# A change to a kernel

A Trainium2 kernel in raw Bass. Each change is traced through the code before it is run; then its result is given, and at the end why.

## The inputs

From the reference program:

~~~python
D_MODEL = 1024
BATCH = 1
SEQ = 512
DEPTH = 2
N_EVEN = (DEPTH + 1) // 2
N_ODD = DEPTH // 2
A_HEADS = 8
HEAD_DIM = 64
A_WIDTH = A_HEADS * HEAD_DIM
ATTN_BLOCK = 128
B_WIDTH = D_MODEL // 2
B_BLOCKS = 8
B_BLOCK_DIM = B_WIDTH // B_BLOCKS
CONV_WIDTH = 4
RG_C = 8.0
IN_AB = 3 * A_WIDTH + A_HEADS + 2 * B_WIDTH
C_WIDTH = 2 * D_MODEL
C_GROUPS = 8
C_GROUP_DIM = C_WIDTH // C_GROUPS
C_CHUNK = 128
MEM_LEN = 256
X_HEADS = 4
X_HEAD_DIM = D_MODEL // X_HEADS
N_GROUPS = 4
EXPERTS_PER_GROUP = 8
N_EXPERTS = N_GROUPS * EXPERTS_PER_GROUP
TOP_K = 2
D_EXPERT = D_MODEL // 2
EPS = 1e-6
kernel_name = "hybrid_fox_rglru_gmlp_hmoe"
~~~

The reference program's inputs, by name, type and shape:

~~~text
x: float32 [1, 512, 1024]
mem: float32 [1, 256, 1024]
norm_mix: float32 [2, 1024]
norm_cross: float32 [2, 1024]
norm_mem: float32 [2, 1024]
norm_ffn: float32 [2, 1024]
ab_w_in: float32 [1, 1024, 2568]
ab_f_bias: float32 [1, 8]
ab_q_gain: float32 [1, 64]
ab_k_gain: float32 [1, 64]
ab_conv_w: float32 [1, 4, 512]
ab_conv_b: float32 [1, 512]
ab_wa: float32 [1, 8, 64, 64]
ab_ba: float32 [1, 512]
ab_wx: float32 [1, 8, 64, 64]
ab_bx: float32 [1, 512]
ab_lambda: float32 [1, 512]
ab_w_out: float32 [1, 1024, 1024]
c_w_in: float32 [1, 1024, 4096]
c_b_in: float32 [1, 4096]
c_v_gain: float32 [1, 2048]
c_w_s: float32 [1, 8, 128, 128]
c_b_s: float32 [1, 8, 128]
c_w_out: float32 [1, 2048, 1024]
x_wq: float32 [2, 1024, 1024]
x_wkv: float32 [2, 1024, 2048]
x_wo: float32 [2, 1024, 1024]
x_q_gain: float32 [2, 256]
x_k_gain: float32 [2, 256]
moe_wg: float32 [2, 1024, 4]
moe_bg: float32 [2, 4]
moe_we: float32 [2, 1024, 32]
moe_be: float32 [2, 32]
moe_w_gate: float32 [2, 32, 1024, 512]
moe_w_up: float32 [2, 32, 1024, 512]
moe_w_down: float32 [2, 32, 512, 1024]
~~~

## The kernel

This version passes the check below. Parts that the changes do not touch are left out, as marked.

~~~python
from contextlib import ExitStack
import concourse.bass as bass
from concourse import mybir
F32 = mybir.dt.float32
F32R = mybir.dt.float32r
U32 = mybir.dt.uint32
I32 = mybir.dt.int32
ACT = mybir.ActivationFunctionType
ALU = mybir.AluOpType
AX = mybir.AxisListType
P = 128
D = 1024
KD = D // P
T = 512
TM = T // P
MEM = 256
MM = MEM // P
# ... lines 18 to 23 left out
X_HEADS, X_DIM = 4, 256
# ... lines 25 to 59 left out
def dense_plan():
    plan, unit = {}, 0
    for layer in range(LAYERS):
        dense = ([("in", 10), ("out", 4)] if layer % 2 == 0 else [("cin", 16), ("cout", 8)])
        for name, units in dense + [("kv", 6), ("xq", 4), ("kv3", 2), ("xo", 4)]:
# ... lines 65 to 98 left out
def first_step(name, layer, c):
    return STEP0["kv3", layer] if (name, c) == ("kv", 3) else STEP0[name, layer] + steps_of(name) * c
def round_plan():
    names, half = [], {}
    for l in range(LAYERS):
        names += [("nmix", l, m) for m in range(TM)]
        if l % 2 == 0:
# ... lines 106 to 112 left out
            names += [("out", l, 1)] + [("nmem", l, m) for m in range(MM)]
            half.update({("out", l, 1): 0, ("nmem", l, 0): 1, ("nmem", l, 1): 1})
        else:
            names += [("cin", l, 0), ("rrow", l, 0)] + [("cin", l, c) for c in range(1, 8)]
            names += [("mix", l, 0), ("cout", l, 0), ("cout", l, 1)] + [("nmem", l, m) for m in range(MM)]
# ... lines 118 to 120 left out
        names += [("kv", l, 0), ("ncross", l, 0), ("kv", l, 1), ("ncross", l, 1), ("kv", l, 2), ("ncross", l, 2), ("ncross", l, 3)]
        names += [("xq", l, 0), ("xkT", l, 0), ("xkT", l, 1), ("xq", l, 1)]
        names += [("kv", l, 3)]
        half.update({("nmix", l, m): l for m in range(TM)})
        half.update({("ncross", l, m): 0 if m == 1 else 1 for m in range(TM)})
        half.update({("kv", l, 0): 1, ("kv", l, 1): 0, ("kv", l, 2): 1, ("xkT", l, 0): 1, ("xkT", l, 1): 1})
        names += [("xo", l, c) for c in range(2)]
        half.update({("xq", l, 0): 0, ("xq", l, 1): 1, ("kv", l, 3): 0, ("xo", l, 0): 0, ("xo", l, 1): 1})
# ... lines 129 to 137 left out
    return {name: i for i, name in enumerate(names)}, half, nth
# ... lines 139 to 141 left out
DENSE = ("in", "out", "cin", "cout", "kv", "xq", "xo")
# ... lines 143 to 148 left out
GAIN_OF = {"in": "mix", "cin": "mix", "kv": "mem", "kv3": "mem", "xq": "cross"}
PACK = {}
PACKED = 0
for _name, _parts, _shape in (("fbias", A_HEADS, (1,)), ("qg", A_DIM, (1,)), ("kg", A_DIM, (1,)),
                              ("convw", P, (4, CONV)), ("convb", P, (4,)), ("bab", P, (4,)), ("bxb", P, (4,)),
                              ("lam", P, (4,)), ("xqg", P, (LAYERS, 2)), ("xkg", P, (LAYERS, 2)),
# ... lines 155 to 161 left out
def program(nc, A, out):
    ctx = ExitStack()
    with ctx:
# ... lines 165 to 171 left out
        def sb(name, shape, dt=F32, over=None, skip=0):
            if over is None:
                off = at[0]
                at[0] += -(-width(shape) // 32) * 32
            else:
                off = spot[over][0] + skip
                assert skip + width(shape) <= spot[over][1], (name, over)
            spot[name] = (off, width(shape))
            return nc.alloc_sbuf_tensor_at(name, shape, dt, offset=off)
        def sem(name):
            return ctx.enter_context(nc.semaphore(name))
        x = sb("x", [P, TM, D])
        ring = sb("ring", [P, RING, UNIT])
        split_buf = sb("split_buf", [P, 2 * STAGE * 512])
        wh = sb("wh", [P, STAGE, 512], F32R, over="split_buf")
        wl = sb("wl", [P, STAGE, 512], F32R, over="split_buf", skip=STAGE * 2048)
        slot6 = sb("slot6", [P, UNIT], over="split_buf")
        acts = sb("acts", [P, 8192])
        ah = sb("ah", [P, KD, T], F32R, over="acts")
        al = sb("al", [P, KD, T], F32R, over="acts", skip=16384)
        nat = sb("nat", [P, 2, D])
        slot7 = sb("slot7", [P, UNIT], over="nat")
        gain = sb("gain", [P, 2, D])
        slot8 = sb("slot8", [P, UNIT], over="gain")
        ident = sb("ident", [P, P])
        before = sb("before", [P, P], F32R)
        ones = sb("ones", [P, P], F32R)
        causal = sb("causal", [P, P], F32R)
        identr = sb("identr", [P, P], F32R)
        ckey = sb("ckey", [P, TM * A_HEADS])
        iota = sb("iota", [P, SLOTS])
        ids = sb("ids", [P, EXPERTS])
        fold = sb("fold", [2 * ROUTES, ROUTES])
        halfp = sb("halfp", [P, 32])
        columns_of = sb("columns_of", [P, 8])
        onecol, slot_no = columns_of[:, 0:1], columns_of[:, 1:3]
        wcol = columns_of[:, 4:6]
# ... lines 209 to 222 left out
        extra = sb("extra", [P, 16384])
        small = sb("small", [P, PACKED])
        assert at[0] <= nc.sbuf_usable_end, (at[0], nc.sbuf_usable_end)
        junk = sb("junk", [P, D], over="work")
        prob = sb("prob", [P, 4, MEM], over="work")
# ... lines 228 to 237 left out
        xqg, xkg, gcol, ub, vg, rbias = sm("xqg"), sm("xkg"), sm("gcol"), sm("ub"), sm("vg"), sm("rbias")
# ... lines 239 to 248 left out
        E = 1024
# ... lines 250 to 259 left out
        pt2 = sb("pt2", [P, PT_COLS], over="nat")
        pt3 = sb("pt3", [P, PT_COLS], over="extra", skip=56 * E)
        negcr = sb("negcr", [P, T], F32R, over="nat", skip=5 * E)
# ... lines 263 to 265 left out
        qn = sb("qn", [P, TM, A_W], over="nat")
        xcT = sb("xcT", [P, 4, T], over="gain")
        iT = sb("iT", [P, 4, T], over="extra", skip=16 * E)
        aT = sb("aT", [P, 4, T], over="gain")
# ... lines 270 to 275 left out
        v1 = sb("v1", [P, TM, C_W], over="extra", skip=0)
        uT = sb("uT", [P, 16, T], over="extra", skip=32 * E)
        gh = sb("gh", [P, 16, T], F32R, over="acts")
        gl = sb("gl", [P, 16, T], F32R, over="extra", skip=32 * E)
        vbias = sb("vbias", [P, 2048], over="nat")
        wsT = sb("wsT", [P, C_GROUPS, P], over="wblk")
        wsn = sb("wsn", [P, C_GROUPS, P], over="extra", skip=28 * 1024)
        bs = sb("bs", [P, C_GROUPS, P], over="work", skip=4096)
        gt = sb("gt", [P, 2, T], over="work")
        vjunk = sb("vjunk", [P, T], over="extra", skip=36 * E)
        mem = sb("mem", [P, MM, D], over="nat")
        mem_junk = sb("mem_junk", [P, D], over="wblk")
# ... lines 288 to 296 stand in the diff
        gmax = sb("gmax", [P, TM], over="extra", skip=21 * E)
        gbest = sb("gbest", [P, TM, 4], over="extra", skip=21 * E + 128)
        gcode = sb("gcode", [P, TM, 4], over="extra", skip=21 * E + 256)
        gtop = sb("gtop", [P, TM], over="extra", skip=21 * E + 384)
        ge = sb("ge", [P, TM, 4], over="extra", skip=21 * E + 448)
        gee = sb("gee", [P, TM, 4], over="extra", skip=21 * E + 512)
        gw = sb("gw", [P, TM, 1], over="extra", skip=21 * E + 576)
        goff = sb("goff", [P, TM, 4], over="extra", skip=21 * E + 640)
        em8 = sb("em8", [P, TM, 8], over="extra", skip=21 * E + 832)
        ei8 = sb("ei8", [P, TM, 8], U32, over="extra", skip=22 * E)
        w01 = sb("w01", [P, TM, 2], over="extra", skip=22 * E + 128)
        ed = sb("ed", [P, TM, 1], over="extra", skip=22 * E + 192)
# ... lines 309 to 321 left out
        yh = sb("yh", [P, D], F32R, over="acts", skip=0)
        yl = sb("yl", [P, D], F32R, over="acts", skip=4 * E)
# ... lines 324 to 334 left out
        tabw = sb("tabw", [P, EXPERTS, TM, 4], F32R, over="nat")
# ... lines 336 to 341 left out
        xnl = sb("xnl", [P, TM, D], F32R, over="extra", skip=32 * E)
        xnh = sb("xnh", [P, TM, D], F32R, over="extra", skip=48 * E)
        ps = ctx.enter_context(nc.psum_tensor("ps", [P, 8, 512], F32))
# ... lines 345 to 349 left out
        consts_ready = sem("consts_ready")
        params = sem("params_loaded")
        x_loaded = [sem(f"x_loaded{m}") for m in range(TM)]
        squares = sem("squares")
        norm_rstd = sem("norm_rstd")
        var_ready, rstd_ready = sem("var_ready"), sem("rstd_ready")
        hi_ready = sem("hi_ready")
        sq_ready, sq_used = sem("sq_ready"), sem("sq_used")
        heads_ready = sem("heads_ready")
        res_added = sem("res_added")
        out_stored = sem("out_stored")
        S = {n: sem(n) for n in (
# ... lines 362 to 368 stand in the diff
            "h_ready hT_done hT_ready yh_ready y_split mixed y_added half_down half_mixed half_out"
        ).split()}
        over_full = [sem(f"over_full{l}") for l in range(LAYERS)]
        over_step = [sem(f"over_step{l}") for l in range(LAYERS)]
        chain, achain, pchain = sem("dve_chain"), sem("act_chain"), sem("pool_chain")
        settled = sem("settled")
        block = ctx.enter_context(nc.Block())
        x_in = A["x"].rearrange("b (m p) d -> p (b m) d", p=P)
        x_out = out.rearrange("b (m p) d -> p (b m) d", p=P)
        mem_in = A["mem"].rearrange("b (m p) d -> p (b m) d", p=P)
        IN_COL = [0, A_W, 3 * A_W + A_HEADS, 2 * A_W, 3 * A_W + A_HEADS + B_W]
        def kcols(w, c0, n):
            return w[:, c0:c0 + n].rearrange("(k p) n -> p k n", p=P)
        def dense_unit(name, l, u):
            if name == "cout":
                c, part = divmod(u, 4)
                return kcols(A["c_w_out"][0], 512 * c, 512)[:, 4 * part:4 * part + 4], 512
            c = u // 2
            w, col = {"in": (A["ab_w_in"][0], IN_COL[c % 5]),
                      "out": (A["ab_w_out"][0], 512 * c),
                      "cin": (A["c_w_in"][0], 512 * ((c + 4) % 8)),
                      "kv": (A["x_wkv"][l], 512 * c),
# ... lines 391 to 397 left out
        def expert_unit(l, q, j):
            stage, p = divmod(j, 2)
# ... lines 400 to 423 left out
        def thin_view(part):
            return thin_w[:, 0:KD * 2 * ROUTES].rearrange("p (k n) -> p k n", n=2 * ROUTES)[:, :, part * ROUTES:(part + 1) * ROUTES]
        def by_row(v):
            return v.rearrange("p (c k) -> p k c", k=KD)
        def half_by_row(v, c):
            return by_row(v)[:, :, 64 * c:64 * (c + 1)]
        def half_row(v, c):
            return v.rearrange("p (k c) -> p k c", k=KD)[:, :, 64 * c:64 * (c + 1)]
        def after(eng, s, n):
            if not isinstance(n, int) or n > 0:
                eng.wait_ge(s, n)
        def nats_upto(kind, l):
            done = NORMS[:NORMS.index((kind, l)) + 1]
            return sum(MM if k == "mem" else TM for k, _ in done)
        def settle(eng):
            eng.sem_inc(settled, 1)
        def first_bank(name):
            return 4 * HALF[name] + (TURN_BANK[name[:2]][name[2]] if name[:2] in TURN_BANK else 0)
        def round_done(eng, name):
            if name[0] in DENSE:
                eng.wait_ge(w_used, first_step(*name) + steps_of(name[0]))
            else:
                eng.wait_ge(acc_done, PLAIN[name] + 1)
            return first_bank(name)
        def took(name):
            return taken[HALF[name]]
        def wait_taken(eng, name):
            eng.wait_ge(taken[HALF[name]], NTH[name] + 1)
# ... lines 452 to 457 left out
        def gain_of_step(t):
            for (name, l), t0 in STEP0.items():
                if t0 <= t < t0 + STEPS * PLAN[name, l][1]:
                    if name not in GAIN_OF:
                        return None
                    at_ = (KINDS.index(GAIN_OF[name]) * LAYERS + l) * KD + (t - t0) % KD
# ... lines 464 to 477 left out
        def split_lo(dve, pos, upto):
            for t in range(pos, upto):
# ... lines 480 to 482 left out
                if g is None:
                    dve.tensor_tensor(wl[:, t % STAGE, :], ring[:, SLOT[unit], 512 * s:512 * (s + 1)],
                                      wh[:, t % STAGE, :].bitcast(F32), ALU.subtract).then_inc(wl_ready, 1)
                else:
                    dve.scalar_tensor_tensor(out=wl[:, t % STAGE, :], in0=ring[:, SLOT[unit], 512 * s:512 * (s + 1)], scalar=g,
                                             in1=wh[:, t % STAGE, :].bitcast(F32), op0=ALU.mult, op1=ALU.subtract)\
                       .then_inc(wl_ready, 1)
            return max(pos, upto)
        def unit_of_step(t):
            for key, t0 in STEP0.items():
                if t0 <= t < t0 + STEPS * PLAN[key][1]:
                    return PLAN[key][0] + (t - t0) // STEPS, (t - t0) % STEPS
            raise AssertionError(t)
        N_STEPS = _steps
        items_x = [(h, i) for h in range(X_HEADS) for i in range(TM)]
        N_ITEMS = len(items_x)
        SCORES, SCORE_BANK, PT_BANK, Q_BANK, O_BANK = 3, (2, 0, 1), (4, 7), (2, 3, 2, 3, 3, 3, 3, 3), 5
# ... lines 500 to 508 left out
        @block.sync
        def _(sp):
            def free_slot(unit, l):
                user = USED_BY[unit]
                if user is not None:
                    dense, moe = units_before(user + 1)
                    if dense > units_before(user)[0]:
                        sp.wait_ge(wl_ready, STEPS * dense)
                    else:
                        sp.wait_ge(stage_used, (moe + 1) // 2)
                elif SLOT[unit] == RING:
                    sp.wait_ge(w_used, STEPS * units_before(unit)[0])
# ... lines 521 to 528 stand in the diff
                    sp.wait_ge(S["o_done"], X_HEADS * (l + 1))
                elif SLOT[unit] in (RING + 5, RING + 6, ONCE):
                    if SLOT[unit] == RING + 6:
                        sp.wait_ge(w_used, STEPS * units_before(unit)[0])
                    sp.wait_ge(acc_done, PLAIN["route", l, 0] + 1)
            def load_dense(name, l, u):
                free_slot(u, l)
                src, cols = dense_unit(name, l, u - PLAN[name, l][0])
                sp.dma_start(slot(u, cols), src).then_inc(ring_full[SLOT[u]], 16)
            sp.dma_start(x[:, 0, :], x_in[:, 0, :]).then_inc(x_loaded[0], 16)
            load_dense("in", 0, 0)
            for m in range(1, TM):
                sp.dma_start(x[:, m, :], x_in[:, m, :]).then_inc(x_loaded[m], 16)
            for (name, l), (u0, n) in PLAN.items():
# ... lines 543 to 546 left out
                for q in range(PAIRS):
                    for j in range(2 * STAGES):
# ... lines 549 to 551 left out
                        if SLOT[u] == RING + 6:
                            n = UNIT // cols // 2
                            for part, half in enumerate(slot_halves(u, cols)):
                                sp.dma_start(half, src[:, n * part:n * (part + 1)]).then_inc(ring_full[SLOT[u]], 16)
                        else:
                            sp.dma_start(slot(u, cols), src).then_inc(ring_full[SLOT[u]], 16)
                if l + 1 < LAYERS:
                    load_dense("cin", l + 1, PLAN["cin", l + 1][0])
                sp.wait_ge(S["tab_ready"], l + 1)
                n = sp.value_load(mosti[0:1, 0:1], min_val=0, max_val=T)
                with sp.If(n > CAP):
                    with sp.Fori(1, PASSES) as c:
                        with sp.If(n > c * CAP):
                            sp.wait_ge(stage_used, STAGES * PAIRS * (l + 1))
                            with sp.Fori(0, PAIRS) as e:
                                for part, k in enumerate((0, 10, 12)):
                                    sp.wait_ge(over_step[l], c * (OVER * PAIRS) + e * OVER + (1 - OVER * PAIRS + k))
                                    for j in range(4):
                                        src, cols = expert_unit(l, e, 4 * part + j)
                                        sp.dma_start(slot(u0 + OVER_AT[j], cols), src).then_inc(over_full[l], 16)
                            sp.wait_ge(over_step[l], c * (OVER * PAIRS) + 1)
                            settle(sp)
                        sp.nop()
                sp.nop()
            for m in range(TM):
                sp.wait_ge(S["half_out"], TM * (LAYERS - 1) + m + 1)
                sp.dma_start(x_out[:, m, 0:512], x[:, m, 0:512]).then_inc(out_stored, 16)
            sp.wait_ge(out_stored, 2 * 16 * TM)
        @block.tensor
        def _(pe):
# ... lines 582 to 585 left out
            def dense(name, l, c, hi, lo, flip=False, rows=TM, ready=None, between={}, k0=0, lead=None):
                b = begin((name, l, c))
                steps = steps_of(name)
                t0 = first_step(name, l, c)
                def step(k, tiles):
                    for m in tiles:
                        for i, (w, a) in enumerate(((wh, hi), (wl, hi), (wh, lo))):
                            flags = dict(start=(k == 0 and i == 0), stop=(k == steps - 1 and i == 2))
                            if flip:
                                mm = pe.matmul(ps[:, b + m, 0:T], w[:, (t0 + k) % STAGE, m * P:(m + 1) * P],
                                               a[:, k, :], **flags)
                            else:
                                mm = pe.matmul(ps[:, b + m, :], a[:, (k + k0) % steps, m * P:(m + 1) * P],
                                               w[:, (t0 + k) % STAGE, :], **flags)
                    return mm
                if lead:
                    for m in range(rows):
                        for k in range(STAGE):
                            lead(m, k)
                            pe.wait_ge(wl_ready, t0 + k + 1)
# ... lines 606 to 608 left out
                for k in range(STAGE if lead else 0, steps):
                    if k in between:
                        between[k]()
                    pe.wait_ge(wl_ready, t0 + k + 1)
# ... lines 613 to 656 left out
            def thin_f(l):
                b = begin(("f", l, 0))
                pe.wait_ge(S["small_lo"], 1)
                for k in range(KD):
                    for i, (part, a) in enumerate(((0, ah), (1, ah), (0, al))):
# ... lines 662 to 730 left out
            def fox(l):
# ... lines 732 to 747 left out
                def tops(r):
                    def run():
                        b = begin(("top", l, r))
                        if r == 0:
                            wait_taken(pe, ("kT", l, 0))
                            pe.wait_ge(S["c_rows"], 1)
                        g, tiles = TOPS[r]
                        for t, i in enumerate(tiles):
# ... lines 756 to 759 left out
                        for t, i in enumerate(tiles):
# ... lines 761 to 774 left out
                def scores(u):
                    g, j = FOX_UNITS[u]
                    n = T - j * P
                    if u >= 2:
                        pe.wait_ge(S["fe_done"], 2 * (u - 1))
# ... lines 780 to 786 left out
                    mm.then_inc(S["fs_done"], 1)
                def values(u):
                    g, j = FOX_UNITS[u]
                    pe.wait_ge(S["fe_done"], 2 * (u + 1))
                    if j == 0 and g >= 2:
                        pe.wait_ge(S["fo_copied"], g - 1)
# ... lines 793 to 798 left out
                    if j == TM - 1:
                        mm.then_inc(S["fo_done"], 1)
# ... lines 801 to 825 left out
                dense("out", l, 0, ah, al, k0=4,
                      ready=lambda k: pe.wait_ge(S["rec_lo"], k + 1) if k < 4 else pe.wait_ge(S["fo_lo"], k - 3))
                pe.wait_ge(S["fo_copied"], A_PAIRS)
                dense("out", l, 1, ah, al, k0=4, between={5: lambda: norm_T("nmem", l, range(MM))})
            def gmlp(l):
# ... lines 831 to 861 left out
                dense("cout", l, 1, gh, gl, between={6: lambda: norm_T("nmem", l, range(MM))})
            def cross(l):
                nc = lambda m: lambda: norm_T("ncross", l, [m])
                dense("kv", l, 0, mh, ml, rows=MM)
                dense("kv", l, 1, mh, ml, rows=MM, between={2: nc(0)})
                dense("kv", l, 2, mh, ml, rows=MM, between={2: nc(1), 6: nc(2)})
                n0 = (2 if l == 0 else 6)
                def k_turn(r):
                    def run():
                        pe.wait_ge(heads_ready, n0 + 2)
                        b = begin(("xkT", l, r))
                        for j in range(4):
                            for m in range(MM):
                                mm = pe.transpose(ps[:, b + j, m * P:(m + 1) * P],
                                                  xkn[:, m, (4 * r + j) * P:(4 * r + j + 1) * P], ident[:, :])
                        mm.then_inc(acc_done, 1)
                    return run
                dense("xq", l, 0, ah, al, lead=tile_ready("ncross", l, {(1, 0): 3}), between={4: k_turn(0), 6: k_turn(1)})
                dense("xq", l, 1, ah, al)
                t0, h0, q0 = N_ITEMS * l, X_HEADS * l, KD * l
# ... lines 882 to 900 stand in the diff
                    if n >= 2:
                        pe.wait_ge(S["pt_copied"], t0 + n - 1)
                    for j in range(MM):
                        mm = pe.transpose(ps[:, PT_BANK[n % 2], j * P:(j + 1) * P], prob[:, n % 4, j * P:(j + 1) * P],
                                          ident[:, :])
                    mm.then_inc(S["pt_done"], 1)
                def values(h):
                    pe.wait_ge(S["pt_copied"], t0 + TM * (h + 1))
                    if h:
                        pe.wait_ge(S["o_copied"], 2 * (h0 + h))
                    for half in range(2):
                        for j in range(MM):
                            mm = pe.matmul(ps[:, O_BANK + half, :],
                                           xv[:, j, h * X_DIM + half * P:h * X_DIM + (half + 1) * P], ptX[h % 2][:, j, :],
                                           start=(j == 0), stop=(j == MM - 1))
                    mm.then_inc(S["o_done"], 1)
# ... lines 917 to 921 left out
                dense("kv", l, 3, mh, ml, rows=MM, between={1: turns(0, 1), 5: turns(2, 3)})
                scores(0)
                half_taken(pe, ("xo", l, 0), 0)
                for n in range(1, SCORES):
                    scores(n)
                half_taken(pe, ("xo", l, 0), 1)
                for n in range(N_ITEMS):
                    if n + SCORES < N_ITEMS:
                        scores(n + SCORES)
                    if n + 1 < N_ITEMS:
# ... lines 932 to 936 left out
                def heads_out(h):
                    return lambda: pe.wait_ge(S["o_copied"], 2 * (h0 + h + 1))
                def first():
                    pe.wait_ge(S["p_done"], t0 + N_ITEMS)
                    heads_out(0)()
                def last_values():
                    values(X_HEADS - 1)
                    heads_out(1)()
                dense("xo", l, 0, ah, al, between={0: first, 1: lambda: transposes(N_ITEMS - 1), 2: last_values, 4: heads_out(2),
                                                   6: heads_out(3)})
                dense("xo", l, 1, ah, al, between={5: lambda: first_turns(l)})
            def gather(b, bank, block):
                n = filled(b)
                for kk in range(2):
                    k = 2 * block + kk
                    for m in range(TM):
                        for i, a in enumerate((xnh, xnl)):
                            mm = pe.matmul(by_expert(ps[:, bank, kk * 256:(kk + 1) * 256], n), a[:, m, k * P:(k + 1) * P],
# ... lines 955 to 966 left out
            def mix_half(q, m, bank, half):
                for i, a in enumerate((yh, yl)):
# ... lines 969 to 1001 left out
            def experts(l):
# ... lines 1003 to 1021 left out
                def first_gathers():
                    pe.wait_ge(S["xn_hi"], 2 * TM * (l + 1))
                    def add_half(a, low, m, block):
                        bank = FIRST_BANKS[block]
                        for kk in range(2):
                            k = 2 * block + kk
                            mm = pe.matmul(ps[:, bank, kk * 256:(kk + 1) * 256], a[:, m, k * P:(k + 1) * P],
                                           oh[:, 0, m, :], start=(m == 0 and not low and kk == 0),
                                           stop=(m == TM - 1 and low and kk == 1))
# ... lines 1031 to 1085 left out
                def last_mix(q):
                    pe.wait_ge(S["selT_ready"], q0 + q + 1)
                    pe.wait_ge(S["y_added"], 4 * (q0 + q))
                    for half in range(2):
                        pe.wait_ge(S["y_split"], 2 * (q0 + q) + half + 1)
                        for m in range(TM):
                            for i, a in enumerate((yh, yl)):
# ... lines 1093 to 1135 left out
                with pe.If(n > CAP):
                    pe.wait_ge(S["y_added"], TM * PAIRS * (l + 1))
                    with pe.Fori(1, PASSES) as c:
                        with pe.If(n > c * CAP):
                            with pe.Fori(0, PAIRS) as e:
# ... lines 1141 to 1144 left out
                                for k in range(KD):
                                    for m in range(TM):
                                        for i, a in enumerate((xnh, xnl)):
# ... lines 1148 to 1192 left out
        def _(act):
            pos = [0]
            links = [0]
            def link(ins):
                links[0] += 1
                ins.then_inc(achain, 1)
                act.wait_ge(achain, links[0])
            def split(key, c, between=None):
                first = first_step(*key, c)
                for s in sorted(between or {}):
                    pos[0] = split_hi(act, pos[0], first + s)
                    between[s]()
                pos[0] = split_hi(act, pos[0], first + steps_of(key[0]))
# ... lines 1206 to 1208 left out
            def tile_square(kind, src, m, throwaway):
# ... lines 1210 to 1212 left out
                act.activation(throwaway[:, :], src[:, m, :], ACT.Square, scale=float(D) ** -0.5,
# ... lines 1214 to 1230 left out
            def mem_squares(l):
                act.wait_ge(S["mem_loaded"], 16 * (l + 1))
                for m in range(MM):
# ... lines 1234 to 1242 left out
            def copy_out(name, dst, tiles, kind):
                b = round_done(act, name)
                act.wait_ge(norm_rstd, nats_upto(kind, name[1]))
                for m in tiles:
                    kw = dict(scale=rnorm[:, KINDS.index(kind), m:m + 1])
                    ins = act.activation(dst(m), ps[:, b + m, :], ACT.Copy, **kw)
                    if m == tiles[-1] and m == (MM if name[0] == "kv" else TM) - 1:
                        ins.then_inc(took(name), 1)
            def fox(l, square):
# ... lines 1252 to 1272 left out
                def q_out():
# ... lines 1274 to 1277 left out
                    act.wait_ge(S["rows_clear"], 1)
                    act.activation(negcr[0:A_HEADS, :], negc[:, :], ACT.Copy).then_inc(S["c_rows"], 1)
# ... lines 1280 to 1288 left out
                split(("in", l), 3, {0: q_round, 1: q_out, 3: k_copy})
# ... lines 1290 to 1293 left out
                act.wait_ge(S["rows_clear"], 2)
# ... lines 1295 to 1299 left out
                for g, (dst, bias) in enumerate(((xbT, bab), (iT, bxb))):
# ... lines 1301 to 1316 left out
                def exps(u):
                    g, j = FOX_UNITS[u]
                    act.wait_ge(S["fs_done"], u + 1)
                    if j == 0 and g >= 2:
                        act.wait_ge(S["fo_done"], g - 1)
                    for e in range(2):
                        h = j * A_HEADS + 2 * g + e
                        act.activation(fox_pt(g, e, j), ps[:, fox_scores(u) + e, 0:T - j * P], ACT.Exp,
                                       bias=ckey[:, h:h + 1]).then_inc(S["fe_done"], 1)
                def output_hi(g):
                    act.wait_ge(S["fo_copied"], g + 1)
                    act.activation(ah[:, g, :], ov[:, g % 2, :], ACT.Copy).then_inc(S["fo_hi"], 1)
                def rec_his():
                    act.wait_ge(S["fo_done"], A_PAIRS - 1)
# ... lines 1331 to 1343 left out
                for m in range(MM):
                    tile_hi(("nmem", l, m), mh, m, KD)
            def gmlp(l, square):
# ... lines 1347 to 1379 left out
                split(("cout", l), 1, {10 + m: (lambda m=m: tile_hi(("nmem", l, m), mh, m, KD)) for m in range(MM)})
            def cross(l):
                split(("kv", l), 0, {3 + 2 * m: (lambda m=m: x_square(2 * l, m)) for m in range(TM - 1)})
                nc_hi = lambda m: lambda: tile_hi(("ncross", l, m), ah, m, KD)
                split(("kv", l), 1, {1: lambda: x_square(2 * l, TM - 1), 4: lambda: head_squares(("kv", l, 0), MM, X_DIM), 7: nc_hi(0)})
                split(("kv", l), 2, {4: lambda: head_squares(("kv", l, 1), MM, X_DIM), 7: nc_hi(1)})
                split_next()
                copy_out(("kv", l, 2), lambda m: xv[:, m, 0:512], range(MM), "mem")
# ... lines 1388 to 1391 left out
                t0, h0, q0 = N_ITEMS * l, X_HEADS * l, KD * l
                def turned(j):
                    act.wait_ge(S["q_turned"], q0 + j + 1)
                    act.activation(xqT[:, j, :], ps[:, Q_BANK[j], :], ACT.Copy, scale=xqg[:, l, j % 2:j % 2 + 1])\
                       .then_inc(S["q_out"], 1)
# ... lines 1397 to 1402 left out
                split(("kv", l), 3, {3: squares(0, 1), 4: squares(2, 3), 5: turns(0, 1), 7: turns(2, 3)})
                split_next(STAGE - 1)
                copy_out(("kv", l, 3), lambda m: xv[:, m, 512:1024], range(MM), "mem")
                split_next(1)
                def exps(n):
                    act.wait_ge(S["mx_done"], t0 + n + 1)
                    if n >= 4:
                        act.wait_ge(S["pt_done"], t0 + n - 3)
                    act.activation(prob[:, n % 4, :], ps[:, SCORE_BANK[n % SCORES], 0:MEM], ACT.Exp, bias=nmax[:, n:n + 1],
                                   accum_out=rsum[:, n:n + 1]).then_inc(S["p_done"], 1)
                def copies(n):
                    h, i = items_x[n]
                    act.wait_ge(S["pt_done"], t0 + n + 1)
                    if h >= 2:
                        act.wait_ge(S["o_done"], h0 + h - 1)
                    act.activation(ptX[h % 2][:, :, i * P:(i + 1) * P],
                                   ps[:, PT_BANK[n % 2], 0:MEM].rearrange("p (j n) -> p j n", n=P),
                                   ACT.Copy).then_inc(S["pt_copied"], 1)
                def output_hi(h, part):
                    act.wait_ge(S["o_done"], h0 + h + 1)
                    act.activation(ah[:, 2 * h + part, :], ps[:, O_BANK + part, :], ACT.Copy).then_inc(S["o_hi"], 1)
                def last_hi():
                    for part in range(2):
                        output_hi(X_HEADS - 1, part)
                for n in range(2):
                    exps(n)
                for n in range(N_ITEMS):
                    if n + 2 < N_ITEMS:
# ... lines 1431 to 1439 left out
                def square(c, m):
                    after(act, S["half_squares"], n + TM * c + m)
                    act.activation(half_junk[:, :], x[:, m, 512 * c:512 * (c + 1)], ACT.Square, scale=float(D) ** -0.5,
# ... lines 1443 to 1477 left out
            def experts(l):
# ... lines 1479 to 1481 left out
                if l + 1 < LAYERS:
                    act.wait_ge(S["ws_turned"], 1)
                    for j, bank in enumerate(WS_BANKS):
# ... lines 1485 to 1490 left out
                def gathered(b, block, bank):
                    act.wait_ge(S["x_gathered"], 4 * (b0 + b) + block + 1)
                    for kk in range(2):
                        k = 2 * block + kk
                        n = filled(b)
                        ins = act.activation(by_expert(xg[:, b % 2, k, :], n), by_expert(ps[:, bank, kk * 256:(kk + 1) * 256], n),
# ... lines 1497 to 1552 left out
            for i, kind in enumerate(KINDS):
# ... lines 1554 to 1572 left out
        def _(dve):
            pos = [0]
            links = [0]
            def link(ins):
                links[0] += 1
                ins.then_inc(chain, 1)
                dve.wait_ge(chain, links[0])
            def split(key, c, between=None):
                first = first_step(*key, c)
                for s in sorted(between or {}):
                    pos[0] = split_lo(dve, pos[0], first + s)
                    between[s]()
                pos[0] = split_lo(dve, pos[0], first + steps_of(key[0]))
# ... lines 1586 to 1598 left out
            def tile_lo(name, hi, lo, m, kts):
# ... lines 1600 to 1603 left out
                dve.tensor_tensor(lo[:, 0:kts, m * P:(m + 1) * P], src,
                                  hi[:, 0:kts, m * P:(m + 1) * P].bitcast(F32), ALU.subtract).then_inc(took(name), 1)
# ... lines 1606 to 1641 left out
            def fox(l):
# ... lines 1643 to 1646 left out
                dve.tensor_tensor(thin_view(1)[:, :, 0:A_HEADS], wsmall[:, :, 0:A_HEADS],
                                  thin_view(0)[:, :, 0:A_HEADS].bitcast(F32), ALU.subtract).then_inc(S["small_lo"], 1)
# ... lines 1649 to 1654 left out
                link(dve.tensor_scalar(xqg[:, :, :], xqg[:, :, :], float(X_DIM) ** -0.5, None, ALU.mult))
# ... lines 1656 to 1669 left out
                def f_sums():
                    dve.wait_ge(S["f_ln"], 2)
                    link(dve.tensor_tensor(zf[:, :], zf[:, :], ef[:, :], ALU.subtract))
                    dve.tensor_tensor_scan(negc[:, :], onecol[0:A_HEADS, :].to_broadcast([A_HEADS, T]), zf[:, :], 0.0,
                                           ALU.mult, ALU.subtract).then_inc(S["negc_ready"], 1)
                    link(dve.tensor_tensor(spl[:, :], lam2[:, :], spl[:, :], ALU.subtract))
# ... lines 1676 to 1688 left out
                def maxima(r):
                    g, tiles = TOPS[r]
                    b = round_done(dve, ("top", l, r))
                    for t, i in enumerate(tiles):
# ... lines 1693 to 1758 left out
                def output(g):
                    dve.wait_ge(S["fo_done"], g + 1)
                    after(dve, S["fo_copied"], g)
                    dve.reciprocal(osum[:, :], ps[:, fox_out(g) + 1, :]).then_inc(S["fo_ready"], 1)
                    dve.wait_ge(S["fo_ready"], g + 1)
                    after(dve, S["fo_hi"], g - 1)
                    after(dve, S["fo_lo"], g - 1)
                    dve.tensor_tensor(ov[:, g % 2, :], ps[:, fox_out(g), :], osum[:, :], ALU.mult).then_inc(S["fo_copied"], 1)
                def output_lo(g):
                    dve.wait_ge(S["fo_copied"], g + 1)
                    dve.wait_ge(S["fo_hi"], g + 1)
                    dve.tensor_tensor(al[:, g, :], ov[:, g % 2, :], ah[:, g, :].bitcast(F32),
                                      ALU.subtract).then_inc(S["fo_lo"], 1)
# ... lines 1772 to 1783 left out
                for m in range(4):
                    dve.wait_ge(S["rec_hi"], m + 1)
                    dve.tensor_tensor(al[:, 4 + m, :], gbT[:, m, :], ah[:, 4 + m, :].bitcast(F32),
                                      ALU.subtract).then_inc(S["rec_lo"], 1)
# ... lines 1788 to 1792 left out
                for m in range(MM):
                    tile_lo(("nmem", l, m), mh, ml, m, KD)
            def gmlp(l):
# ... lines 1796 to 1848 left out
                def gated(*kts):
                    def run():
                        for kt in kts:
                            r, j = divmod(kt, 2)
# ... lines 1853 to 1869 left out
                between = {10 + m: (lambda m=m: tile_lo(("nmem", l, m), mh, ml, m, KD)) for m in range(MM)}
                between[3] = lambda: residual(("cout", l, 0), 512, False)
                split(("cout", l), 1, between)
            def cross(l):
                last = ("out", l, 1, 512) if l % 2 == 0 else ("cout", l, 1, 512)
                args = (MM, 2, X_DIM)
                xkh = lambda c: lambda: head_scales(("kv", l, c), *args, lambda m: xkn[:, m, 512 * c:512 * (c + 1)])
                split(("kv", l), 0, {3 + m: (lambda m=m: residual(last[:3], last[3], True, (m,))) for m in range(TM)})
                nc_lo = lambda m: lambda: tile_lo(("ncross", l, m), ah, al, m, KD)
                split(("kv", l), 1, {4: lambda: head_means(("kv", l, 0), *args), 6: xkh(0), 8: nc_lo(0)})
                split(("kv", l), 2, {4: lambda: head_means(("kv", l, 1), *args), 6: xkh(1), 8: nc_lo(1)})
                split_next()
                wait_taken(dve, ("kv", l, 2))
                for m in range(2, TM):
                    nc_lo(m)()
                def k_out(r):
                    def run():
                        b = round_done(dve, ("xkT", l, r))
# ... lines 1888 to 1893 stand in the diff
                xqh = lambda c: lambda: head_scales(("xq", l, c), *args, lambda m: xqn[:, m, 512 * c:512 * (c + 1)])
# ... lines 1895 to 1903 stand in the diff
                       .then_inc(S["mx_done"], 1)
                def normalise(n):
                    dve.wait_ge(S["p_done"], t0 + n + 1)
                    link(dve.reciprocal(rinv[:, n:n + 1], rsum[:, n:n + 1]))
                    dve.tensor_scalar(prob[:, n % 4, :], prob[:, n % 4, :], rinv[:, n:n + 1], None,
                                      ALU.mult).then_inc(S["pn_done"], 1)
                def output_lo(h, part):
                    dve.wait_ge(S["o_hi"], 2 * (h0 + h) + part + 1)
                    dve.tensor_tensor(al[:, 2 * h + part, :], ps[:, O_BANK + part, :],
                                      ah[:, 2 * h + part, :].bitcast(F32), ALU.subtract).then_inc(S["o_copied"], 1)
                def last_lo():
                    for part in range(2):
                        output_lo(X_HEADS - 1, part)
                for n in range(SCORES):
                    maxima(n)
                for n in range(N_ITEMS):
# ... lines 1920 to 1925 stand in the diff
                def small_scale():
                    dve.wait_ge(S[f"small_loaded{l + 1}"], 32)
                    dve.tensor_tensor(wsmall[:, :, :], wsmall[:, :, :],
                                      gcol[:, l, :].unsqueeze(2).to_broadcast([P, KD, ROUTES]), ALU.mult)\
                       .then_inc(S["small_scaled"], 1)
                def half_added():
                    b = round_done(dve, ("xo", l, 0))
                    for m in range(TM):
                        dve.tensor_tensor(x[:, m, 0:512], ps[:, b + m, :], x[:, m, 0:512], ALU.add).then_inc(S["x_half"], 1)
                    dve.engine_nop().then_inc(took(("xo", l, 0)), 1)
                def low(c, m):
                    dve.wait_ge(S["xt_hi"], 2 * TM * l + TM * c + m + 1)
                    bank = m if c == 0 else m % 3
                    dve.tensor_tensor(al[:, 4 * c:4 * c + 4, m * P:(m + 1) * P],
                                      ps[:, bank, :].rearrange("p (k n) -> p k n", n=P),
                                      ah[:, 4 * c:4 * c + 4, m * P:(m + 1) * P].bitcast(F32), ALU.subtract)\
# ... lines 1942 to 1961 left out
            def small_lo(l):
                dve.wait_ge(S["small_hi"], l + 2)
                dve.tensor_tensor(thin_view(1), wsmall[:, :, :], thin_view(0).bitcast(F32), ALU.subtract)\
                   .then_inc(S["small_lo"], 1)
            def route(l):
# ... lines 1967 to 1982 left out
                link(dve.scalar_tensor_tensor(out=gcode[:, :, :], in0=gbest[:, :, :], scalar=float(2 * GROUPS),
                                              in1=ids[:, 0:GROUPS].unsqueeze(1).to_broadcast(four),
                                              op0=ALU.mult, op1=ALU.subtract))
                link(dve.tensor_reduce(gtop[:, :], gcode[:, :, :], AX.X, ALU.max))
                link(dve.tensor_tensor(goff[:, :, :], gtop[:, :].unsqueeze(2).to_broadcast(four), gcode[:, :, :], ALU.subtract))
# ... lines 1988 to 2002 left out
                dve.tensor_tensor(ge[:, :, :], lg[:, :, 0:GROUPS], gmax[:, :].unsqueeze(2).to_broadcast(four),
                                  ALU.subtract).then_inc(S["g_sub"], 1)
                dve.tensor_tensor(ed[:, :, :], em8[:, :, 1:2], em8[:, :, 0:1], ALU.subtract).then_inc(S["e_sub"], 1)
# ... lines 2006 to 2025 left out
            def split_table():
# ... lines 2027 to 2030 left out
                dve.tensor_tensor(tabw[:, :, :, 1], tab[:, :, :, 1], tabw[:, :, :, 0].bitcast(F32), ALU.subtract)
                dve.tensor_tensor(tabw[:, :, :, 3], each, tabw[:, :, :, 2].bitcast(F32), ALU.subtract)
# ... lines 2033 to 2041 left out
            def rows_out(l):
                for i, rows in enumerate((table_rows, scale_rows)):
# ... lines 2044 to 2064 left out
            def results_lo():
                return dve.tensor_tensor(yl[:, :], ps[:, Y:Y + 2, :].rearrange("p a n -> p (a n)"), yh[:, :].bitcast(F32),
                                         ALU.subtract)
            def result_lo(half):
                part = slice(512 * half, 512 * (half + 1))
                return dve.tensor_tensor(yl[:, part], ps[:, Y + half, :], yh[:, part].bitcast(F32), ALU.subtract)
# ... lines 2071 to 2073 left out
            def xn_lo(l, c, m):
                dve.wait_ge(S["xn_hi"], 2 * TM * l + TM * c + m + 1)
                dve.tensor_tensor(half_row(xnl[:, m, :], c), half_by_row(x[:, m, :], c), half_row(xnh[:, m, :], c).bitcast(F32),
                                  ALU.subtract).then_inc(S["xn_lo"], 1)
# ... lines 2078 to 2197 left out
        def _(pool):
            links = [0]
            def link(ins):
                links[0] += 1
                ins.then_inc(pchain, 1)
                pool.wait_ge(pchain, links[0])
# ... lines 2204 to 2210 left out
            def xn_low(l, c, m):
                pool.wait_ge(S["xn_hi"], 2 * TM * l + TM * c + m + 1)
                pool.tensor_tensor(half_row(xnl[:, m, :], c), half_by_row(x[:, m, :], c), half_row(xnh[:, m, :], c).bitcast(F32),
                                   ALU.subtract).then_inc(S["xn_low"], 1)
# ... lines 2215 to 2258 left out
            for l in range(LAYERS):
# ... lines 2260 to 2262 left out
                if l % 2 == 0:
# ... lines 2264 to 2268 left out
                    pool.memset(negcr[:, :].bitcast(F32), 0.0).then_inc(S["rows_clear"], 1)
                    round_done(pool, ("kT", l, 0))
                    pool.memset(negm[:, :].bitcast(F32), 0.0).then_inc(S["rows_clear"], 1)
                    pool.wait_ge(S["rec_ready"], 4)
                    pool.wait_ge(S["fo_done"], A_PAIRS)
# ... lines 2274 to 2281 left out
                norm_power("mem", MM)
                if l % 2:
                    for kt in range(16):
                        pool.wait_ge(S["gt_hi"], kt + 1)
                        pool.tensor_tensor(gl[:, kt, :], gt[:, kt % 2, :], gh[:, kt, :].bitcast(F32),
                                           ALU.subtract).then_inc(S["gt_lo"], 1)
                norm_power("cross", TM)
                power(2 * MM, "mem", MM)
                power(2 * MM, "mem", MM)
                power(2 * TM, "cross", TM)
                power(2 * TM, "cross", TM)
                pool.wait_ge(S["o_copied"], 2 * X_HEADS * (l + 1))
# ... lines 2294 to 2312 left out
def layout(inputs):
# ... lines 2314 to 2329 left out
    for name, key in (("xqg", "x_q_gain"), ("xkg", "x_k_gain"), ("gcol", "norm_ffn")):
# ... lines 2331 to 2334 left out
    for j, key in enumerate(("ab_wa", "ab_wx")):
# ... lines 2336 to 2340 left out
def kernel(**inputs):
# ... lines 2342 to 2346 left out
    out = nc.dram_tensor("out_x", (1, T, D), F32, kind="ExternalOutput").ap()
# ... lines 2348 to 2350 left out
~~~

## The check

Each version is built for the chip and then run in the instruction-level simulator with its race detector on. The run must end, and the outputs must be finite and agree with the reference within bounds. A version can fail by a data race, a semaphore race, a deadlock, NaN or inf, wrong values, a read of memory that it has not written, or a refusal by the build. The simulator fills memory that was never written with NaN and refuses most reads of bytes that still belong to an earlier tile.

## Change 1, to the kernel above

~~~diff
--- before.py
+++ after.py
@@ -288,9 +288,11 @@
         mh = sb("mh", [P, KD, MEM], F32R, over="extra", skip=0)
         ml = sb("ml", [P, KD, MEM], F32R, over="extra", skip=8 * E)
         xkn = sb("xkn", [P, MM, D], over="extra", skip=24 * E)
-        xkT = sb("xkT", [P, KD, MEM], over="extra", skip=32 * E)
+        xkT = sb("xkT", [P, KD, MEM], F32R, over="extra", skip=32 * E)
+        xkl = sb("xkl", [P, KD, MEM], F32R, over="nat")
         xv = sb("xv", [P, MM, D], over="extra", skip=40 * E)
-        xqT = sb("xqT", [P, KD, T], over="extra", skip=48 * E)
+        xqT = sb("xqT", [P, KD, T], F32R, over="extra", skip=48 * E)
+        xql = sb("xql", [P, KD // 2, T], F32R, over="gain")
         xqn = sb("xqn", [P, TM, D], over="extra", skip=16 * E)
         ptX = [sb(f"ptX{h}", [P, MM, T], over="extra", skip=4 * h * E) for h in range(2)]
         lg = sb("lg", [P, TM, 36], over="extra", skip=20 * E)
@@ -362,7 +364,7 @@
             "small_loaded0 small_loaded1 small_loaded2 small_hi small_lo "
             "f_z f_e f_ln negc_ready v_ready xb_ready sp_e sp_ln xc_ready rg_sig rg_l rg_exp rg_var "
             "rg_sqrt rec_ready rec_hi rec_lo gate_ready "
-            "rows_clear c_rows fs_done fe_done fo_done fo_copied fo_ready fo_hi fo_lo q_turned q_out s_done mx_done p_done pn_done pt_done pt_copied o_done o_hi o_copied "
+            "rows_clear c_rows fs_done fe_done fo_done fo_copied fo_ready fo_hi fo_lo q_turned q_out q_low s_done mx_done p_done pn_done pt_done pt_copied o_done o_hi o_copied "
             "gains_loaded gains_loaded2 gains_turned gains_ready f_scaled k_rounded k_copied gb_scaled u_scaled u_out blocks_loaded mem_loaded spatial_done v_pre v_out vbias_loaded bs_loaded v_scaled ws_loaded ws_masked ws_turned wsT_ready gt_ready gt_hi gt_lo "
             "g_sub g_exp e_sub e_exp cnt_ready tab_ready "
             "small_scaled x_half xt_turned xt_hi xt_lo half_squares x_rstd xn_hi xn_lo xn_low lg_copied oh_tile oh_ready x_gathered xg_ready rows_src rows_turned rows_ready selT_ready wcol_ready silu_done logit_tile "
@@ -521,8 +523,10 @@
                 elif SLOT[unit] == RING + 1:
                     sp.wait_ge(acc_done, PLAIN["nmem", l, MM - 1] + 1)
                     sp.wait_ge(squares, nats_upto("mem", l))
+                    sp.wait_ge(S["s_done"], N_ITEMS * (l + 1))
                 elif SLOT[unit] == RING + 2:
                     sp.wait_ge(S["rec_ready"], 4)
+                    sp.wait_ge(S["s_done"], N_ITEMS * (l + 1))
                 elif SLOT[unit] == RING + 3:
                     sp.wait_ge(S["pt_done"], N_ITEMS * (l + 1))
                 elif SLOT[unit] == RING + 4:
@@ -882,19 +886,21 @@
                 def turn(j):
                     pe.wait_ge(heads_ready, n0 + 3 + j // 4)
                     if j >= 2:
-                        pe.wait_ge(S["q_out"], q0 + (j - 1 if j < 4 else j))
+                        pe.wait_ge(S["q_low"], q0 + (j - 1 if j < 4 else j))
                     for m in range(TM):
                         mm = pe.transpose(ps[:, Q_BANK[j], m * P:(m + 1) * P], xqn[:, m, j * P:(j + 1) * P], ident[:, :])
                     mm.then_inc(S["q_turned"], 1)
                 def scores(n):
                     h, i = items_x[n]
                     if i == 0:
-                        pe.wait_ge(S["q_out"], q0 + max(2 * h + 2, 4))
+                        pe.wait_ge(S["q_low"], q0 + max(2 * h + 2, 4))
                     if n >= SCORES:
                         pe.wait_ge(S["p_done"], t0 + n - SCORES + 1)
                     for kk in range(2):
-                        mm = pe.matmul(ps[:, SCORE_BANK[n % SCORES], 0:MEM], xqT[:, 2 * h + kk, i * P:(i + 1) * P],
-                                       xkT[:, 2 * h + kk, :], start=(kk == 0), stop=(kk == 1))
+                        j = 2 * h + kk
+                        for t, (q_, k_) in enumerate(((xqT[:, j, :], xkT), (xqT[:, j, :], xkl), (xql[:, j % 4, :], xkT))):
+                            mm = pe.matmul(ps[:, SCORE_BANK[n % SCORES], 0:MEM], q_[:, i * P:(i + 1) * P], k_[:, j, :],
+                                           start=(j % 2 == 0 and t == 0), stop=(j % 2 == 1 and t == 2))
                     mm.then_inc(S["s_done"], 1)
                 def transposes(n):
                     pe.wait_ge(S["pn_done"], t0 + n + 1)
@@ -1888,6 +1894,11 @@
                         for j in range(4):
                             ins = dve.tensor_scalar(xkT[:, 4 * r + j, :], ps[:, b + j, 0:MEM], xkg[:, l, j % 2:j % 2 + 1],
                                                     None, ALU.mult)
+                        link(ins)
+                        for j in range(4):
+                            ins = dve.scalar_tensor_tensor(out=xkl[:, 4 * r + j, :], in0=ps[:, b + j, 0:MEM],
+                                                           scalar=xkg[:, l, j % 2:j % 2 + 1],
+                                                           in1=xkT[:, 4 * r + j, :].bitcast(F32), op0=ALU.mult, op1=ALU.subtract)
                         ins.then_inc(took(("xkT", l, r)), 1)
                     return run
                 args = (TM, 2, X_DIM)
@@ -1895,9 +1906,23 @@
                 split(("xq", l), 0, {6: k_out(0), 8: k_out(1)})
                 split(("xq", l), 1, {3: lambda: head_means(("xq", l, 0), *args), 5: xqh(0)})
                 means = lambda *ms: lambda: head_means(("xq", l, 1), ms, 2, X_DIM)
-                split(("kv", l), 3, {3: means(0, 1), 4: means(2, 3), 7: xqh(1)})
+                t0, h0, q0 = N_ITEMS * l, X_HEADS * l, KD * l
+                def query_low(j):
+                    dve.wait_ge(S["q_out"], q0 + j + 1)
+                    if j >= 4:
+                        dve.wait_ge(S["s_done"], t0 + 2 * TM * (j // 4 - 1) + TM * ((j - 4) // 2 + 1))
+                    dve.scalar_tensor_tensor(out=xql[:, j % 4, :], in0=ps[:, Q_BANK[j], :], scalar=xqg[:, l, j % 2:j % 2 + 1],
+                                             in1=xqT[:, j, :].bitcast(F32), op0=ALU.mult, op1=ALU.subtract)\
+                       .then_inc(S["q_low"], 1)
+                def first_lows():
+                    query_low(0)
+                    query_low(1)
+                def next_lows():
+                    query_low(2)
+                    query_low(3)
+                    xqh(1)()
+                split(("kv", l), 3, {3: means(0, 1), 4: means(2, 3), 6: first_lows, 7: next_lows})
                 split_next()
-                t0, h0 = N_ITEMS * l, X_HEADS * l
                 def maxima(n):
                     dve.wait_ge(S["s_done"], t0 + n + 1)
                     dve.tensor_reduce(nmax[:, n:n + 1], ps[:, SCORE_BANK[n % SCORES], 0:MEM], AX.X, ALU.max, negate=True)\
@@ -1920,6 +1945,8 @@
                     normalise(n)
                     if n + SCORES < N_ITEMS:
                         maxima(n + SCORES)
+                    if n % 2 and n < 8:
+                        query_low(4 + n // 2)
                     if n % TM >= 2 and n > TM:
                         output_lo(n // TM - 1, n % TM - 2)
                 split(("xo", l), 0, {4: last_lo})
~~~

### Trace

1. Hunks in order.
 - Tiles: `xkT` and `xqT` become F32R. `xkl` [P,8,256] goes over `nat`, and `xql` [P,4,512] goes over `gain`.
 - Semaphores: `q_low` joins the list behind `S`.
 - `free_slot`: the RING+1 and RING+2 branches gain `s_done >= N_ITEMS * (l + 1)`.
 - PE: `turn` and `scores` wait on `q_low` instead of `q_out`, and each score becomes six matmuls.
 - DVE `k_out`: a link, then four ops that write `xkl`.
 - DVE: `query_low`, called four times inside `kv` 3 and four times in the item loop. `t0`, `h0`, `q0` move earlier.

2. Space. `xkl` is 8·256·4 = 8192 bytes and `nat` is 2·1024·4 = 8192. `xql` is 4·512·4 = 8192 and `gain` is 8192. The assert in `sb` holds with equality. An F32R element has the same width, so `xkT` still ends at 40E and `xqT` at 64E.

3. Operand legality. `scalar_tensor_tensor` takes in0 from PSUM, in1 from SBUF and a pointer scalar from SBUF. That is one PSUM tensor input, which satisfies the Trainium skill's PSUM page: a VectorE instruction may take at most one. All operands start at partition 0. Both factors of each matmul are F32R tiles written as F32R: `xqT` by ACT Copy, `xkT` by `tensor_scalar`, the lows by the same form that writes `wl`. The output is 256 fp32 columns, inside one bank.

4. Accumulation flags. For h=1: j=2, t=0 starts and j=3, t=2 stops. Six matmuls go to one bank with one start. The terms are hi·hi, hi·lo and lo·hi, and the lows are scale·PSUM − hi with the same gain column as the hi. The `j % 4` index gives slots 0,1 for heads 0 and 2, and slots 2,3 for heads 1 and 3. The values are right.

5. `k_out`. Could `xkl` read a stale `xkT`? `link(ins)` waits for the fourth multiply; VectorE is strict FIFO by the Trainium skill's PSUM page, so the earlier three are done too. `took(("xkT", l, r))` moves to the last subtraction, so the bank stays held until both readings end. PE sees `xkT` and `xkl` through a later DVE increment of `q_low`.

6. Does `mem`, also in `nat`, still have readers when `xkl` is written? PE reads it in the `nmem` transposes, which precede the `xkT` transposes that `round_done` waits for. ACT reads it in `mem_squares`; the `norm_rstd` path through pool follows those squares, and the copy-outs of `kv` wait for it. The wait inside `head_scales` is left out. The key rows it produces are what `k_turn` transposes after `heads_ready`.

7. `gain`. Layer 0's `xcT` and `aT` belong to the recurrence, whose output passes through `out`, the residual and `ncross` before any query exists. By layer 1 the expert weights that used slot8 have been consumed before x takes its last expert sums of layer 0. The opposite direction is the expert load: it now waits for `s_done` 16 or 32, which counts every score that reads `xkl` and `xql`. Whether a layer-1 unit in RING+2 gets `USED_BY` None is in lines not printed; the RING+1 and RING+3 branches carry `l`, which suggests a per-layer first use.

8. Does SP block itself on the new wait? The last scores are issued in the item loop before `dense("xo", ...)`, and ACT and DVE split the first steps of `xo` ahead of that loop, so `s_done` 16 needs only loads through the first unit of `xo`. The RING+3 branch already waits for `pt_done` 16, whose last transpose sits inside `xo`, so such units come after the `xo` loads. The slot table itself is left out.

9. First four turns. PE runs `turns(0, 1)` at step 1 of `kv` 3. ACT copies them at its 5. DVE at its 6 has split steps 0 to 5; step 5 needs a staging slot last used at step 4 or earlier, which PE has issued before stopping at its 5. Then `first_lows` gets `q_out` 1,2 and posts `q_low` 1,2. PE at step 5 needs 1 for j=2 and 2 for j=3, and proceeds. ACT splits 5 and 6, then copies 2,3. DVE's `next_lows` posts 3,4 and only then runs `xqh(1)`. Nothing before that needs `xqh(1)`: `turn(0..3)` asks for `heads_ready` n0+3. No cycle.

10. Banks. Turn 2 reuses bank 2 after `q_low` 1, and turn 3 reuses bank 3 after `q_low` 2. `scores(0)` uses bank 2 after `q_low` 4, so ACT and DVE have both left it. Turn 4 on bank 3 needs `q_low` 4, and turn 7 needs 7. ACT and DVE never read the bank together, since `query_low` waits for `q_out`.

11. Item loop. `query_low(4)` runs at n=1 and needs `s_done` t0+4; PE issues score 3 at n=0. j=5 at n=3 also needs 4. j=6 at n=5 and j=7 at n=7 need 8, and score 7 is issued at PE n=4. That score needs `p_done` 5, so `maxima(4)`, done at DVE n=1 ahead of the low. Slots 0,1 are free after head 0 and slots 2,3 after head 1, which matches. `scores(8)` at PE n=5 needs `q_low` 6, posted at DVE n=3; `scores(12)` at n=9 needs 8, posted at n=7.

12. Could turns 4 to 7 close a cycle? DVE n=1 waits for `q_out` 5, while transposes(2), issued at PE n=1 or n=2, need DVE n=2. Turn 4 must therefore precede transposes(2), and ACT's copy must precede copies(2). Those call sites are left out (PE 932–936, ACT 1431–1439). A turn at each even n would fit: turn 5 at n=2 needs `q_low` 5, from DVE n=1. No printed line contradicts it.

13. Counts. `q_low` is raised by DVE only, eight per layer, and q0 = 8l. In layer 1 turn 2 waits for 9, which layer 0's eight cannot meet. No `q_low` wait mixes two producers.

14. Weighing. The printed lines show no fault. The remaining risks are the unseen turn placement (a hang) and the unseen slot reuse of `gain` (a race). The riskiest new access is the overlay of `xkl` and `xql` on slots of expert weights; `sp.wait_ge(S["s_done"], N_ITEMS * (l + 1))` closes it. A pass is expected.

Verdict before the run: it passes the check (chance of passing: 74 in 100).

### Result

The version passed the check. It also gave the right result on a Trainium2 chip.

## Why change 1 passed

A near version read memory that it had not written, or went out of bounds:

~~~text
RuntimeError: Attempt to read data for sbuf tensor xkl_142 (id: 99) accessed memory that's potentially conflicting with
  - xqn_146 (line 180, 
~~~

From that version to this one (the hunks that bear on the fault; 2 others are left out):

~~~diff
--- before.py
+++ after.py
@@ -291,8 +290,8 @@
         xkn = sb("xkn", [P, MM, D], over="extra", skip=24 * E)
         xkT = sb("xkT", [P, KD, MEM], F32R, over="extra", skip=32 * E)
-        xkl = sb("xkl", [P, MM, D], F32R, over="extra", skip=24 * E)
+        xkl = sb("xkl", [P, KD, MEM], F32R, over="nat")
         xv = sb("xv", [P, MM, D], over="extra", skip=40 * E)
         xqT = sb("xqT", [P, KD, T], F32R, over="extra", skip=48 * E)
-        xql = sb("xql", [P, KD, T], F32R, over="pages")
+        xql = sb("xql", [P, KD // 2, T], F32R, over="gain")
         xqn = sb("xqn", [P, TM, D], over="extra", skip=16 * E)
         ptX = [sb(f"ptX{h}", [P, MM, T], over="extra", skip=4 * h * E) for h in range(2)]
@@ -903,6 +899,6 @@
                     for kk in range(2):
                         j = 2 * h + kk
-                        for t, (q_, k_) in enumerate(((xqT, xkT[:, j, :]), (xqT, key_low(j)), (xql, xkT[:, j, :]))):
-                            mm = pe.matmul(ps[:, SCORE_BANK[n % SCORES], 0:MEM], q_[:, j, i * P:(i + 1) * P], k_,
+                        for t, (q_, k_) in enumerate(((xqT[:, j, :], xkT), (xqT[:, j, :], xkl), (xql[:, j % 4, :], xkT))):
+                            mm = pe.matmul(ps[:, SCORE_BANK[n % SCORES], 0:MEM], q_[:, i * P:(i + 1) * P], k_[:, j, :],
                                            start=(j % 2 == 0 and t == 0), stop=(j % 2 == 1 and t == 2))
                     mm.then_inc(S["s_done"], 1)
@@ -1901,5 +1897,5 @@
                         link(ins)
                         for j in range(4):
-                            ins = dve.scalar_tensor_tensor(out=key_low(4 * r + j), in0=ps[:, b + j, 0:MEM],
+                            ins = dve.scalar_tensor_tensor(out=xkl[:, 4 * r + j, :], in0=ps[:, b + j, 0:MEM],
                                                            scalar=xkg[:, l, j % 2:j % 2 + 1],
                                                            in1=xkT[:, 4 * r + j, :].bitcast(F32), op0=ALU.mult, op1=ALU.subtract)
@@ -1914,5 +1910,7 @@
                 def query_low(j):
                     dve.wait_ge(S["q_out"], q0 + j + 1)
-                    dve.scalar_tensor_tensor(out=xql[:, j, :], in0=ps[:, Q_BANK[j], :], scalar=xqg[:, l, j % 2:j % 2 + 1],
+                    if j >= 4:
+                        dve.wait_ge(S["s_done"], t0 + 2 * TM * (j // 4 - 1) + TM * ((j - 4) // 2 + 1))
+                    dve.scalar_tensor_tensor(out=xql[:, j % 4, :], in0=ps[:, Q_BANK[j], :], scalar=xqg[:, l, j % 2:j % 2 + 1],
                                              in1=xqT[:, j, :].bitcast(F32), op0=ALU.mult, op1=ALU.subtract)\
                        .then_inc(S["q_low"], 1)
~~~

The tile `xkl` could most easily break by its lifetime: it is written in `k_out` and read by every one of the 16 `scores`.

The near version put it at `over="extra", skip=24 * E`, which is 24E to 32E. `xqn` starts at 16E and takes 4·1024·4 = 16384 bytes, so it also covers 24E to 32E: its tiles m=2 and m=3 lie exactly on `xkl`. `k_out` runs during `xq` 0, and `xqh(0)` and `xqh(1)` write `xqn` afterwards, before the scores. The message names `xkl` and `xqn`; the reading instruction is not shown, and is likely the hi·lo matmul in `scores`. `xkn` shares those bytes safely because its last readers are the `xkT` transposes.

Here `xkl` lies `over="nat"`, 8192 bytes in 8192, away from `xqn`. `sp.wait_ge(S["s_done"], N_ITEMS * (l + 1))` holds back later loads into that space until the last score. `xql` is halved into `gain`, and the `s_done` wait in `query_low` keeps a slot until its old head is scored: 4 for j=4 and 5, 8 for j=6 and 7.

The rule, that the simulator refuses most reads of bytes that still belong to another tile, comes from the check and the message.

The trace in hindsight. The forecast was right. Step 7 decided it, with step 11 for the reuse of `xql`: the counts 4, 4, 8, 8 and the posts `q_low` 6 and 8 recount correctly.

Step 1 is false in "`t0`, `h0`, `q0` move earlier": on DVE only `t0` and `h0` stood there before, and `q0` is new. Nothing rests on it.

Step 6 tested `nat` against `mem` only, and no step set `xkl` against `xqn`, the pair that broke the near version; separate base tiles make them disjoint.

Steps 7 and 8 rested on the left-out slot plan, and step 12 on left-out call sites of the turns; "transposes(2), issued at PE n=1" is also a guess. The pass settles the hang of step 12 and the slot doubt of step 7 for the checker, and the chip run gave the right result.

To carry over. When a new tile is laid over another's space, compare its whole byte range and its last read with every tile sharing that space, including one written between its write and that read. A neighbour that shares the bytes safely may simply die sooner.
